# A change to a kernel

A Trainium2 kernel in raw Bass. Each change is traced through the code before it is run; then its result is given, and at the end why.

## The inputs

From the reference program:

~~~python
D_MODEL = 1024
BATCH = 1
SEQ = 256
DEPTH = 2
GRID_W = 64
HEAD_DIM = 128
ATTN_WIDTH = D_MODEL
N_HEADS = ATTN_WIDTH // HEAD_DIM
N_KV_HEADS = 2
GROUP = N_HEADS // N_KV_HEADS
KV_WIDTH = N_KV_HEADS * HEAD_DIM
Q_BLOCK = 128
ROPE_THETA = 10000.0
ROPE_HALF = HEAD_DIM // 2
POOL_WINDOWS = (2, 4, 8, 16)
N_POOL_GROUPS = 4
POOL_WIDTH = D_MODEL // 2
POOL_GROUP_DIM = POOL_WIDTH // N_POOL_GROUPS
IN_COLS = ATTN_WIDTH + 2 * KV_WIDTH + POOL_WIDTH + 2 * D_MODEL
N_PEER_HEADS = 8
PEER_QUERY_DIM = 512
SUBKEY_DIM = PEER_QUERY_DIM // 2
N_KEYS = 128
N_EXPERTS = N_KEYS * N_KEYS
PEER_TOPK = 16
TOKEN_BLOCK = 128
N_ADA = 6
EPS = 1e-6
DEPTH_2 = 4
N_MIXERS = 3
HEAD_DIM_2 = 64
ROT_DIM = HEAD_DIM_2 // 4
ROPE_THETA_2 = 500000.0
NORM_EPS = 1e-6
D_FF = 4 * D_MODEL
DIFF_HEADS = D_MODEL // (2 * HEAD_DIM_2)
DIFF_QK_WIDTH = DIFF_HEADS * 2 * HEAD_DIM_2
DIFF_V_DIM = 2 * HEAD_DIM_2
DIFF_IN = 2 * DIFF_QK_WIDTH + DIFF_HEADS * DIFF_V_DIM
DENSE_Q_BLOCK = 128
MOBA_TOPK = 3
def setup_inputs(seed=0):
    out = dict(first_inputs(seed))
    for name, value in second_inputs(seed + 1).items():
        if name != "x":
            out[name + "_2"] = value
    return out
def setup_inputs(seed=0):
    import zlib
    import numpy as np
    out = dict(_drawn_inputs(seed))
    spreads = {}
    factors = {'q_norm_w': 8.0,
     'k_norm_w': 8.0,
     'pool_scale': 2.972,
     'mlp_norm_g_2': 3.204,
     'diff_lam_q2_2': 4.059,
     'diff_subln_g_2': 3.852,
     'swa_b_in_2': 25.668,
     'swa_sinks_2': 18.377,
     'final_norm_g_2': 7.86}
    for name, (base, spread) in spreads.items():
        noise = np.random.default_rng([zlib.crc32(name.encode()), seed]).standard_normal(out[name].shape)
        drawn = base * np.exp(spread * noise) if base else spread * noise
        out[name] = __import__('jax').numpy.asarray(drawn.astype(out[name].dtype))
    for name, factor in factors.items():
        out[name] = (out[name] * factor).astype(out[name].dtype)
    return out
~~~

## The kernel

This version passes the check below. Parts that the changes do not touch are left out, as marked.

~~~python
from contextlib import ExitStack
import concourse.bass as bass
import numpy as np
from concourse import mybir
F32 = mybir.dt.float32
F32R = mybir.dt.float32r
I32 = mybir.dt.int32
U32 = mybir.dt.uint32
ALU = mybir.AluOpType
ACT = mybir.ActivationFunctionType
AX = mybir.AxisListType.X
P = 128
D = 1024
S = 256
NT = S // P
KC = D // P
UC = 512
RING = 4
RING2 = 2
NPC = 4
# ... lines 21 to 42 left out
SWA_UNITS = [(D, 256), (0, UC), (UC, 256), (UC + 256, 256)]
# ... lines 44 to 47 left out
COFF = {}
# ... lines 49 to 53 left out
def const_table():
    t = np.zeros((P, CW), np.float32)
    def put(name, a):
        lo, hi = COFF[name]
        t[:, lo:hi] = a.reshape(P, hi - lo)
# ... lines 59 to 71 left out
    for w in POOL_WINDOWS:
        lo = np.clip(tok - w // 2, 0, S)
        hi = np.clip(tok + w // 2, 0, S)
        m = ((k >= lo[:, None]) & (k < hi[:, None])) / (hi - lo)[:, None].astype(np.float64) - np.eye(S)
# ... lines 76 to 104 left out
GQA = Mixer(8, 1, 128, 1280, 4, 4, 10, 128.0 ** -0.5, "zero")
# ... lines 106 to 112 left out
class Counts:
    def __init__(self, ring=RING):
        self.ring = ring
        self.unit = 0
# ... lines 117 to 125 left out
        self.slot = [0] * ring
    def next_slot(self):
        s = self.unit % self.ring
        self.unit += 1
        self.slot[s] += 1
# ... lines 131 to 138 stand in the diff
        ("ada", 10), ("ada", 11), ("mix", 3)]
SUM_AT = {u: q for q, u in enumerate(SUMS)}
def unit_table():
    at, n = {}, [0] * RING
    for u, slot in FIRST_UNITS + LATER_UNITS:
        n[slot] += 1
# ... lines 145 to 151 stand in the diff
INS2 = ["positions_2", "attn_norm_g_2", "mlp_norm_g_2", "diff_w_in_2", "diff_w_out_2",
        "diff_lam_q1_2", "diff_lam_k1_2", "diff_lam_q2_2", "diff_lam_k2_2", "diff_subln_g_2",
        "moba_w_in_2", "moba_w_out_2", "swa_w_in_2", "swa_b_in_2", "swa_sinks_2", "swa_w_out_2",
        "mlp_w_up_2", "mlp_w_down_2", "final_norm_g_2"]
def program(nc, T, out):
    with ExitStack() as ctx:
        def sb(name, shape, dt=F32):
            return ctx.enter_context(nc.sbuf_tensor(name, shape, dt))
        def sem(name):
            return ctx.enter_context(nc.semaphore(name))
        ctx.enter_context(nc.allow_non_contiguous_dma(reason="small parameter vectors"))
        const = sb("const", [P, CRES])
        def cst(name):
            lo, hi = COFF[name]
            return const[:, lo:hi]
# ... lines 167 to 170 left out
        xT = sb("xT", [P, KC, S])
# ... lines 172 to 176 left out
        ring = sb("ring", [P, RING, KC, UC])
        vbuf_at = nc.sbuf_base
        vbuf = sb("vbuf", [P, GB, D])
        rowb = sb("rowb", [P, 2, D])
        prow = sb("prow", [P, P])
        pcol = sb("pcol", [P, P])
        modc = sb("modc", [P, 48])
        cact = sb("cact", [P, KC])
        aff = sb("aff", [P, 4, KC])
# ... lines 186 to 213 left out
        psT = ctx.enter_context(nc.psum_tensor("psT", [P, 2, 512], F32))
        psS = ctx.enter_context(nc.psum_tensor("psS", [P, 2, 512], F32))
# ... lines 216 to 225 left out
        skn = ring[:, 2, 0:2, :].rearrange("p j (q d) -> p j q d", q=2)
        m8 = prow
        wst = rowb[:, 0, :].rearrange("p (b g c) -> p b g c", b=2, g=TOPK)
# ... lines 229 to 232 left out
        ring3 = ring[:, 3, :, :].rearrange("p k n -> p (k n)")
        ring2 = ring[:, 2, 2:8, :].rearrange("p k n -> p (k n)")
# ... lines 235 to 244 left out
        def tr_bank(b):
            return (psT, psS)[b // 4 % 2][:, b // 2 % 2, :]
        def gqa_bank(b):
            return {8: psT[:, 0, :], 0: psT[:, 1, :], 2: psT[:, 0, :], 4: psT[:, 1, :], 6: psS[:, 1, :]}[b]
        def swa_bank(b):
            return {8: psS[:, 1, :], 0: psT[:, 0, :], 2: psT[:, 1, :], 4: lin[:, 2, :], 6: lin[:, 3, :]}[b]
# ... lines 251 to 264 left out
        mix_sums = modc[:, 0:4 * NMIX]
# ... lines 266 to 270 left out
        ws = split_tensor("weights_split", [P, NPC, 2, D], ring_at + 2 * 4 * KC * UC)
        xh = split_tensor("xT_high", [P, KC, S], xT_at)
        xl = split_tensor("xT_low", [P, KC, S], vbuf_at + 2 * 4 * D)
        xl1 = split_tensor("first_xT_low", [P, KC, S], tokb_at)
        a_s = split_tensor("act_split", [P, 2, 2, 4 * S], proj_at)
        def raw_unit(slot):
            if slot < 2:
                return ring[:, slot, :, :].rearrange("p k n -> p (k n)")
            return vbuf[:, 4 * slot - 8:4 * slot - 4, :].rearrange("p b d -> p (b d)")
# ... lines 280 to 288 left out
        def raw_piece(slot, p, kind, w):
            if kind == "block":
                return ring[:, slot, :, p * P:(p + 1) * P]
            return ring[:, slot, :, :].rearrange("p k n -> p (k n)")[:, p * w:(p + 1) * w]
        def part(p, which, kind, w):
            a = ws[:, p, which, 0:w]
            return a.rearrange("p (k n) -> p k n", k=KC) if kind == "block" else a
# ... lines 296 to 317 left out
        s_ada = sem("ada_done")
        acc_ready = sem("ada_partial_sums_ready")
# ... lines 320 to 359 left out
        rl_done = sem("relu_done")
        a_done = sem("mlp_act_ready")
        hi_ready = sem("piece_high_ready")
        lo_ready = sem("piece_low_ready")
        pc_used = sem("piece_used")
# ... lines 365 to 371 stand in the diff
        ahi_done = sem("act_high_ready")
        lam_e = sem("lambda_exponents")
        lam_x = sem("lambda_exps")
        rope_arg = sem("rope_args_ready")
        rope_cs = sem("rope_tables_ready")
        dchain = sem("dve_step")
# ... lines 378 to 383 left out
        cleared = [ld, sk_ld, mix_ld, [s_par, s_wide, s_poolw, x_ready, n_sq, n_rec, n_rstd,
                   xn_ready, tr_done, tr_used, lin_done, lin_used, p_tr, p_col, s_ada,
                   acc_ready, qk_ready, hn_sq, hn_rs, sc_done, sc_used, sm_max,
                   ex_done, pn_done, pt_copied, pt_done, pv_done, pv_used, pl_mm, pl_cp, tok_ready,
# ... lines 388 to 394 stand in the diff
            if alone and not isinstance(value, int):
                eng.sem_inc(waits_met, 1)
        def layer_end(eng, l):
# ... lines 398 to 400 left out
        @block.sync
        def _(sp):
            def unit(u, src, *free):
# ... lines 404 to 411 stand in the diff
                return w.rearrange("(k p) n -> p k n", p=P)[:, :, lo:lo + n]
            sp.dma_start(cact[:, :], T["c"].rearrange("a (k p) -> p (a k)", p=P)).then_inc(s_c, 16)
            for n in range(NMIX):
                if n == 2:
                    sp.dma_start(x[:, :, :], T["x"][0].rearrange("(t p) d -> p t d", p=P)).then_inc(s_const, 16)
                sp.dma_start(ring[:, n, :, :], cols_of(T["ada_w"][0], n * UC, UC)).then_inc(pre_ld[n], 16)
            sp.dma_start(const[:, :], T["consts"][:, 0:CRES]).then_inc(s_const, 16)
            sp.wait_ge(pre_acc, 1)
            sp.dma_start(ring[:, 0, :, :], cols_of(T["w_in"][0], 0, UC)).then_inc(in0_ld, 16)
            for l in range(DEPTH):
# ... lines 422 to 425 left out
                sp.dma_start(prow[72:76, :], T["pool_scale"][l].rearrange("(r j) -> r j", j=P)).then_inc(s_par, 16)
                def w_in(n, *free):
                    unit(("in", n), cols_of(T["w_in"][l], n * UC, UC), *free)
# ... lines 429 to 435 stand in the diff
                sp.dma_start(wrow[:, 0, :], T["q_norm_w"][l].rearrange("(a d) -> a d", a=1).to_broadcast([P, HD1])).then_inc(s_wide, 16)
                sp.dma_start(wrow[:, 1, :], T["k_norm_w"][l].rearrange("(a d) -> a d", a=1).to_broadcast([P, HD1])).then_inc(s_wide, 16)
                sp.dma_start(mixw[:, :, :], T["pool_mix_w"][l].rearrange("g c d -> c g d")).then_inc(s_wide, 16)
                for g in range(2):
                    lo = (3 * g + 2) * D
                    sp.dma_start(rowb[:, g, :], T["ada_b"][l][lo:lo + D].rearrange("(a d) -> a d", a=1).to_broadcast([P, D])).then_inc(s_wide, 16)
                w_in(1, pre_acc, 2)
                ada(5)
                w_in(2, *split(0))
                ada(6, *summed(4))
                w_in(3, *split(1))
                ada(7, *summed(5))
                w_in(4, *split(2))
# ... lines 449 to 462 stand in the diff
                    else:
                        wait_loop(sp, q_done, 2 * h - 2)
                    sp.dma_start(ring[:, j, :, :], cols_of(T["w_query"][l], h * UC, UC)
# ... lines 466 to 473 left out
                def mix_load(n, *free):
                    sp.wait_ge(*free)
                    for t in range(2):
# ... lines 477 to 482 stand in the diff
                ada(11, lin_done, 10)
                for j in range(2):
# ... lines 485 to 487 left out
                sp.wait_ge(s_ada, len(SUMS))
# ... lines 489 to 493 left out
                if l + 1 < DEPTH:
                    sp.wait_ge(v_free, NSET * 2 * PH)
                    sp.dma_start(ring[:, 0, :, :], cols_of(T["w_in"][l + 1], 0, UC)).then_inc(in0_ld, 16)
# ... lines 497 to 503 left out
            sp.dma_start(rowb[:, 0, :], T["final_norm_w"].rearrange("(a d) -> a d", a=1).to_broadcast([P, D])).then_inc(s_par, 16)
            sp.dma_start(rowb[:, 1, :], T["final_norm_g_2"].rearrange("(a d) -> a d", a=1).to_broadcast([P, D])).then_inc(s_par, 16)
# ... lines 506 to 512 left out
            for i, m in enumerate(MIXERS2):
# ... lines 514 to 522 left out
                def unit2(src, kc=KC, cols=UC):
                    slot, _ = C.next_slot()
                    if C.unit > RING2:
                        sp.wait_ge(lo_ready, NPC * (C.unit - RING2))
                    dst = ring[:, slot, :, :].rearrange("p k n -> p (k n)")[:, 0:kc * cols]
                    sp.dma_start(dst.rearrange("p (k n) -> p k n", k=kc), src).then_inc(ld[slot], 16)
                for lo, cols in units:
                    unit2(cols_of(w_in[slot], lo, cols), cols=cols)
                for n in range(2):
                    unit2(cols_of(w_o[slot], n * UC, UC))
# ... lines 533 to 536 left out
                u0 = C.unit
                with sp.Fori(0, 3) as r:
                    for k, src in enumerate((down[2 * r], up[2 * r + 2], down[2 * r + 1], up[2 * r + 3])):
                        wait_loop(sp, lo_ready, 16 * r + NPC * (u0 + k - RING2 + 1))
                        at = (u0 + k) % RING2
                        dst = ring[:, at, :, :].rearrange("p k n -> p (k n)")
                        sp.dma_start(dst.rearrange("p (k n) -> p k n", k=KC if k % 2 else 4), src).then_inc(ld[at], 16)
# ... lines 544 to 551 left out
        def _(pe):
            def tr_group(C, srcs):
                if C.tr >= 2:
                    pe.wait_ge(tr_used, C.tr - 1)
                for n, src in enumerate(srcs):
                    mm = pe.transpose(psT[:, C.tr % 2, n * P:(n + 1) * P], src, ident)
                mm.then_inc(tr_done, 1)
                C.tr += 1
            def tr_all(C, buf):
                for k in range(0, KC, 2):
# ... lines 562 to 598 left out
            def swa_columns(C, b):
                for n in range(4):
                    blk, t = b + n // 2, n % 2
                    src = xn[:, t, (blk - 8) * P:(blk - 7) * P] if b == 8 else proj[:, t, blk * P:(blk + 1) * P]
                    mm = pe.transpose(swa_bank(b)[:, n * P:(n + 1) * P], src, ident)
# ... lines 604 to 609 left out
            def first_linear(C, n, at):
                pair = 2 * (n % 2)
                if n >= 2:
# ... lines 613 to 619 stand in the diff
                        for k in (2 * p, 2 * p + 1):
                            tok = slice(t * P, (t + 1) * P)
                            w = [ws[:, p, q, (k % 2) * UC:(k % 2 + 1) * UC] for q in range(2)]
                            mm = three(lin[:, pair + t, :], (xh[:, k, tok], xl1[:, k, tok]), w, k == 0, k == KC - 1)
                    mm.then_inc(*((pc_used, 1) if p < NPC - 1 else (lin_done, 1)))
                C.lin += 1
            def gqa_columns(C, b, free=None):
                if free is not None:
                    pe.wait_ge(tr_used, free)
                for n in range(4):
                    blk, t = b + n // 2, n % 2
                    mm = pe.transpose(gqa_bank(b)[:, n * P:(n + 1) * P], proj[:, t, blk * P:(blk + 1) * P], ident)
                mm.then_inc(tr_done, 1)
                C.tr += 1
            def attention(C, m, v_piece=None, late=None):
# ... lines 635 to 637 left out
                for i in range(m.nsub + 4):
# ... lines 639 to 642 left out
                    if i < m.nsub:
                        g = C.sc + i
                        qb, kb, lo, hi = m.score_operands(i)
                        if g >= 2:
                            pe.wait_ge(sc_used, g - 1)
                        for t in range(NT):
                            n = m.keys(t)
                            mm = pe.matmul(psS[:, g % 2, t * S:t * S + n], qkT[lo:hi, qb, t * P:(t + 1) * P],
                                           qkT[lo:hi, kb, 0:n], start=True, stop=True)
# ... lines 652 to 684 left out
            def mix_sum(n, first=False):
                q = n if first else SUM_AT["mix", n]
                acc = ada_acc[:, q % 2, :]
                pe.wait_ge(pre_acc if first else acc_ready, q + 1)
                done = pre_sum if first else s_ada
                for j in range(4):
                    mm = pe.matmul(psS[:, 0, 256 + 4 * n + j:256 + 4 * n + j + 1], acc[:, j * P:(j + 1) * P],
                                   cst("iota")[:, 1:2], start=True, stop=True, skip_group_check=True)
                mm.then_inc(done, 1)
            def ada_sum(n):
                q = SUM_AT["ada", n]
                pe.wait_ge(acc_ready, q + 1)
                acc = ada_acc[:, q % 2, :]
                row = {4: psS[:, 1, :], 5: psT[:, 1, :], 10: psS[:, 1, :], 11: psS[:, 1, :]}
                if n in row:
                    mm = pe.matmul(row[n], ones, acc, start=True, stop=True)
                else:
                    for j in range(4):
                        mm = pe.matmul(psS[:, 0, 4 * n + j:4 * n + j + 1], acc[:, j * P:(j + 1) * P], ones[:, 0:1],
                                       start=True, stop=True)
                mm.then_inc(s_ada, 1)
# ... lines 706 to 708 left out
            with pe.Fori(0, DEPTH) as l:
# ... lines 710 to 714 left out
                def sums_in(n):
                    def at(p):
                        if p == 2 and 1 <= n < 5:
                            ada_sum(3 + n)
                        if p == 3 and n == 7:
                            ada_sum(8)
                    return at
                for n in range(8):
                    first_linear(C, n, sums_in(n))
                    if n == 4:
                        pe.wait_ge(gate_read, 1)
                        pe.wait_ge(lin_used, 4)
                        for g in range(NPG):
                            for kt in range(NT):
                                lo = COFF["pool"][0] + (g * NT + kt) * S
                                mm = pe.matmul(psT[:, g // 2, (g % 2) * S:(g % 2 + 1) * S],
                                               proj[:, kt, 1536 + g * P:1536 + (g + 1) * P], const[:, lo:lo + S],
# ... lines 732 to 738 left out
                                           start=True, stop=True)
                        mm.then_inc(pl_mm, 1)
                pe.wait_ge(pl_cp, 2)
# ... lines 742 to 748 stand in the diff
                attention(C, GQA)
                pe.wait_ge(pt_copied, C.out)
                pe.wait_ge(pv_used, 4)
# ... lines 752 to 757 left out
                def heads_at(k):
                    if k % 2 == 0:
                        pe.wait_ge(tr_used, tr0 + k // 2 + 1)
# ... lines 761 to 771 stand in the diff
                    pe.wait_ge(ld[slot], landed)
                    linear_by_k(C, xT, KC, ring[:, slot, :, :], heads_at if n == 0 else first_mixes)
                tr1 = C.tr
# ... lines 775 to 781 stand in the diff
                        token_group(1)
                def rest_merged(k):
                    if k % 2 == 0:
# ... lines 785 to 792 left out
                for n in range(2):
                    slot, landed = UNIT_AT["w", n]
                    pe.wait_ge(ld[slot], landed)
                    linear_by_k(C, xT, KC, ring[:, slot, :, :], rest_merged if n == 0 else last_sums)
# ... lines 797 to 799 left out
                def query_keys(h, j):
# ... lines 801 to 805 left out
                    for q in range(2):
                        for c in range(2):
                            mm = pe.transpose(psS[:, 1, (2 * q + c) * NKEY:(2 * q + c + 1) * NKEY],
# ... lines 809 to 811 left out
                def query_rows(h, j, part):
                    b = (2, 3, 0, 1)[part]
                    if part == 0:
                        wait_loop(pe, sk_used, h + 1)
                    if part == 2:
                        wait_loop(pe, q_used, 2 * h + 1)
                    for k in range(KC):
                        mm = pe.matmul(psS[:, 1, (b % 2) * S:(b % 2 + 1) * S], ring[:, j, k, b * P:(b + 1) * P],
                                       xT[:, k, :], start=(k == 0), stop=(k == KC - 1))
                    if part % 2:
                        mm.then_inc(q_done, 1)
                def key_scores(h):
                    wait_loop(pe, q_used, 2 * h + 2)
                    for t in range(NT):
                        for q in range(2):
                            for c in range(2):
                                mm = pe.matmul(psS[:, 1, (2 * t + q) * NKEY:(2 * t + q + 1) * NKEY],
# ... lines 829 to 864 left out
                for h in range(2):
                    query_keys(h, h)
                    for half in range(2):
                        query_rows(h, h, 2 * half)
                        query_rows(h, h, 2 * half + 1)
                        if h == 0:
                            for k in range(0, KC, 4):
# ... lines 872 to 909 left out
            def linear_piece(cols, p):
# ... lines 911 to 913 left out
                pe.wait_ge(lo_ready, NPC * C.unit + p + 1)
# ... lines 915 to 921 left out
                mm.then_inc(pc_used, 1)
# ... lines 923 to 925 left out
            for i, m in enumerate(MIXERS2):
# ... lines 927 to 975 left out
                def up(n, b, q0):
                    if not (isinstance(n, int) and n + ub < 2):
                        wait_loop(pe, rl_done, n + (ub - 1))
                    for p in range(NPC):
                        wait_loop(pe, lo_ready, q0 + (p + 1))
# ... lines 981 to 984 left out
                        mm.then_inc(pc_used, 1)
                def first_up(q0):
                    if ub:
                        pe.wait_ge(rl_done, ub - 1)
                    for kh in range(2):
                        for p in range(NPC):
                            if kh == 0:
                                pe.wait_ge(lo_ready, q0 + p + 1)
# ... lines 993 to 998 left out
                            if kh == 1:
                                mm.then_inc(pc_used, 1)
                            elif p == 1:
                                row_groups(C, 2, lin1 + 1)
                def down(n, b, q0):
                    wait_loop(pe, a_done, n + (ub + 1))
                    for p in range(NPC):
                        wait_loop(pe, lo_ready, q0 + (p + 1))
# ... lines 1007 to 1011 left out
                        mm.then_inc(pc_used, 1)
                def last_down(n, b, q0):
                    pe.wait_ge(a_done, n + (ub + 1))
                    for half in range(2):
                        for p in range(NPC):
                            pe.wait_ge(lo_ready, q0 + (p + 1))
# ... lines 1018 to 1021 left out
                            if half == 1:
                                mm.then_inc(pc_used, 1)
# ... lines 1024 to 1043 left out
        def _(act):
            chain = [0]
            def link(ins):
                chain[0] += 1
                ins.then_inc(achain, 1)
                act.wait_ge(achain, chain[0])
# ... lines 1050 to 1102 left out
            with act.Fori(0, DEPTH) as l:
# ... lines 1104 to 1107 left out
                def first_high(n, p):
# ... lines 1109 to 1113 left out
                    if n:
                        act.wait_ge(*((pc_used, 3 * (n - 1) + p + 1) if p < NPC - 1 else (lin_done, n)))
                    act.activation(part(p, 0, "flat", D), raw_unit(slot)[:, p * D:(p + 1) * D], ACT.Copy).then_inc(hi_ready, 1)
                for p in range(NPC):
                    first_high(0, p)
                for p in range(NPC):
                    act.wait_ge(xf_ready, p + 1)
                    act.activation(xh[:, 2 * p:2 * p + 2, :].rearrange("p k s -> p (k s)"),
                                   xT_full(p).rearrange("p k s -> p (k s)"), ACT.Copy).then_inc(xh_ready, 1)
                for n in range(8):
# ... lines 1124 to 1135 left out
                    if n == 2:
# ... lines 1137 to 1142 left out
                        a.then_inc(hd_sq, 1)
# ... lines 1144 to 1157 left out
                def query_copies(h):
                    wait_loop(act, sk_done, h + 1)
                    act.activation(skT.rearrange("p a k -> p (a k)"), psS[:, 1, :], ACT.Copy).then_inc(sk_used, 1)
                    for half in range(2):
                        wait_loop(act, q_done, 2 * h + half + 1)
                        lo = 2 - 2 * half
                        act.activation(qTx[:, lo:lo + 2, :].rearrange("p a s -> p (a s)"), psS[:, 1, :], ACT.Copy).then_inc(q_used, 1)
# ... lines 1165 to 1176 left out
                act.wait_ge(tr_used, 6 * KC // 2 + 1)
# ... lines 1178 to 1215 left out
            def high_at(slot, landed, q0, kind, w, first=False, pieces=range(NPC)):
                if pieces[0] == 0:
                    wait_loop(act, ld[slot], landed)
                for p in pieces:
                    if not first:
                        wait_loop(act, pc_used, q0 + (p + 1 - NPC))
                    act.activation(part(p, 0, kind, w), raw_piece(slot, p, kind, w), ACT.Copy).then_inc(hi_ready, 1)
# ... lines 1223 to 1233 left out
            def xT_high(C, gains, k0=0, k1=KC):
                for k in range(k0, k1, 2):
# ... lines 1236 to 1242 left out
                    a.then_inc(xh_ready, 1)
                    C.tr += 1
            for i, m in enumerate(MIXERS2):
# ... lines 1246 to 1252 left out
                def projected(n, done):
                    act.wait_ge(pc_used, done)
# ... lines 1255 to 1285 left out
                def relu(n, b):
                    wait_loop(act, pc_used, (2 * n - 1) * NPC + (q + NPC) if not isinstance(n, int) else q + (NPC if n == 0 else 2 * n * NPC))
                    if not (isinstance(n, int) and n + ub < 2):
                        wait_loop(act, a_done, n + (ub - 1))
                    act.activation(rl(b), (psS, psT)[b][:, :, :].rearrange("p b n -> p (b n)"), ACT.Relu).then_inc(rl_done, 1)
# ... lines 1291 to 1323 left out
        def _(dve):
            chain = [0]
            def link(ins):
                chain[0] += 1
                ins.then_inc(dchain, 1)
                dve.wait_ge(dchain, chain[0])
# ... lines 1330 to 1357 left out
            def tr_copy(C, dst, scale=None, shift=None, bank=None):
                dve.wait_ge(tr_done, C.tr + 1)
                for b in range(2):
                    src = (psT[:, C.tr % 2, :] if bank is None else bank)[:, b * S:(b + 1) * S]
# ... lines 1362 to 1374 left out
            def residual_unit(C, gates, n):
                dve.wait_ge(lin_done, C.lin + 1)
                pair = 2 * (C.lin % 2)
                for t in range(NT):
                    xs = x[:, t, n * UC:(n + 1) * UC]
                    tmp = xn[:, t, n * UC:(n + 1) * UC]
                    link(dve.tensor_tensor(tmp, lin[:, pair + t, :], gates[:, n * UC:(n + 1) * UC], ALU.mult))
                    ins = dve.tensor_tensor(xs, xs, tmp, ALU.add)
                ins.then_inc(lin_used, 1)
                C.lin += 1
                if n == 1:
                    dve.wait_ge(lin_used, C.lin)
                    dve.sem_inc(x_ready, 1)
                    C.x += 1
            def low_at(slot, q0, kind, w, pieces=range(NPC)):
                for p in pieces:
                    wait_loop(dve, hi_ready, q0 + (p + 1))
                    dve.tensor_tensor(part(p, 1, kind, w), raw_piece(slot, p, kind, w), part(p, 0, kind, w).bitcast(F32),
                                      ALU.subtract).then_inc(lo_ready, 1)
# ... lines 1394 to 1423 left out
            def xT_low(C, gains, k0=0, k1=KC):
                for k in range(k0, k1, 2):
                    C.xh += 1
                    dve.wait_ge(xh_ready, C.xh)
# ... lines 1428 to 1440 left out
            def gqa_columns(C, m, b):
                tr_copy(C, lambda c: qkT[:, b + c, :], None if b == 8 else (lambda c: m.scale), bank=gqa_bank(b))
            def swa_columns(C, m, b):
                tr_copy(C, lambda c: qkT[:, b + c, :], None if b == 8 else (lambda c: m.scale), bank=swa_bank(b))
            def attention(C, m, after=None, beside=None):
                for i in range(m.nsub + 4):
                    if beside is not None:
                        beside(i)
                    if i < m.nsub:
# ... lines 1450 to 1453 left out
                        for t in range(NT):
                            n = m.keys(t)
                            mask = cst(m.mask)[:, t * S:t * S + n]
                            ins = dve.tensor_tensor_reduce(sm[:, g % 2, t, 0:n], psS[:, g % 2, t * S:t * S + n], mask, -1.0, 3e38,
                                                           ALU.add, ALU.min, smax[:, g % 2, t:t + 1])
# ... lines 1459 to 1476 left out
            def head_squares(o):
                for t in range(NT):
                    sl = tokb[:, t, o * P:(o + 1) * P]
                    ins = dve.tensor_tensor_reduce(xn[:, t, o * P:(o + 1) * P], sl, sl, 1.0, 0.0, ALU.mult, ALU.add,
# ... lines 1481 to 1491 left out
            def shares(C, m, i):
                dve.wait_ge(ex_done, C.sc + i + 2)
                if m is SWA:
                    link(dve.tensor_tensor(esum[:, i:i + 2, :], esum[:, i:i + 2, :], esink[:, i:i + 2, :], ALU.add))
                link(dve.reciprocal(rsum[:, i:i + 2, :], esum[:, i:i + 2, :]))
            def probs(C, m, o):
# ... lines 1498 to 1503 left out
                for t in range(NT):
                    n = m.keys(t)
                    ins = dve.scalar_tensor_tensor(out=pr[:, o % 2, t, 0:n], in0=pair_exp(2 * o + 1, t)[:, 0:n], scalar=r[:, t:t + 1],
                                                   in1=pair_exp(2 * o, t)[:, 0:n], op0=ALU.mult, op1=ALU.add)
                ins.then_inc(pn_done, 1)
            def first_low(n, p):
                slot = UNIT_AT["in", n][0] if n else 0
                dve.wait_ge(hi_ready, NPC * n + p + 1)
                dve.tensor_tensor(part(p, 1, "flat", D), raw_unit(slot)[:, p * D:(p + 1) * D], part(p, 0, "flat", D).bitcast(F32),
                                  ALU.subtract).then_inc(lo_ready, 1)
            def first_xT(C, g):
                dve.wait_ge(tr_done, C.tr + 1)
                for b in range(2):
                    k = 2 * g + b
                    ins = dve.tensor_scalar(xT_full(g)[:, b, :], psT[:, C.tr % 2, b * S:(b + 1) * S], aff[:, 0, k:k + 1],
                                            modc[:, k:k + 1], ALU.mult, ALU.add)
# ... lines 1520 to 1522 left out
                dve.sem_inc(xf_ready, 1)
            def first_xT_low(g):
                dve.wait_ge(xh_ready, g + 1)
                dve.tensor_tensor(xl1[:, 2 * g:2 * g + 2, :].rearrange("p k s -> p (k s)"), xT_full(g).rearrange("p k s -> p (k s)"),
                                  xh[:, 2 * g:2 * g + 2, :].rearrange("p k s -> p (k s)").bitcast(F32), ALU.subtract).then_inc(xl_ready, 1)
            def partial_sums(acc, w, ready, half=None):
                if half != 1:
                    link(dve.tensor_scalar(acc, w[0], cact[:, 0:1], None, ALU.mult))
                for k in {None: range(1, KC), 0: range(1, KC // 2), 1: range(KC // 2, KC)}[half]:
                    ins = dve.scalar_tensor_tensor(out=acc, in0=w[k], scalar=cact[:, k:k + 1], in1=acc,
                                                   op0=ALU.mult, op1=ALU.add)
                    if k < KC - 1:
                        link(ins)
                    else:
                        ins.then_inc(ready, 1)
# ... lines 1538 to 1544 stand in the diff
                        dve.wait_ge(s_ada, q - 1)
                partial_sums(ada_acc[:, q % 2, :], [src[:, k, :] for k in range(KC)], acc_ready, half)
            def next_mix_unit(n):
                q = SUM_AT["mix", n]
# ... lines 1549 to 1562 stand in the diff
                link(dve.tensor_tensor(row, row, src, ALU.add))
            dve.memset(base_f[:, :], 0.0).then_inc(pchain, 1)
            dve.wait_ge(pchain, 1)
            dve.wait_ge(s_cact, 1)
            for n in range(NMIX):
# ... lines 1568 to 1570 left out
                partial_sums(ada_acc[:, n % 2, :], [ring[:, n, k, :] for k in range(KC)], pre_acc)
            dve.wait_ge(s_const, 32)
            dve.wait_ge(pre_sum, NMIX)
            link(dve.tensor_copy(mix_sums[:, :], psS[:, 0, 256:256 + 4 * NMIX]))
            restart_chain()
            with dve.Fori(0, DEPTH) as l:
                C = Counts()
                chain[0] = 0
                dve.wait_ge(p_tr, 1)
# ... lines 1580 to 1586 stand in the diff
                first_xT(C, 1)
                first_xT_low(0)
                first_low(0, 1)
                first_xT(C, 2)
                first_xT_low(1)
# ... lines 1592 to 1602 stand in the diff
                    ada_unit(4 + n, 1)
                    lows(n + 1, 2)
                dve.wait_ge(hd_sq, 1)
                r = st[:, 24:44]
                link(dve.tensor_scalar(r, r, 1.0 / P, EPS, ALU.mult, ALU.add))
# ... lines 1608 to 1610 left out
                gate_row(0, 0, psS[:, 1, :])
                gate_row(0, 1, psT[:, 1, :])
                dve.sem_inc(gate_read, 1)
# ... lines 1614 to 1623 left out
                def rotate(t, r):
# ... lines 1625 to 1634 left out
                    dve.tensor_tensor(x1, tt[0], tt[1], ALU.subtract)
                    link(dve.tensor_tensor(x2, tt[2], tt[3], ALU.add))
# ... lines 1637 to 1643 left out
                rotate(1, 0)
                lows(7, 0)
                rotate(1, 1)
# ... lines 1647 to 1664 stand in the diff
                    pair = 2 * (C.lin % 2)
                    half = n % 2
                    cols = slice(half * UC, (half + 1) * UC)
                    gc = (2048 if n < 2 else 3072) + half * UC
                    for t in range(NT):
                        to = tokb[:, t, cols] if n < 2 else pool_tmp[:, t, :]
                        ins = dve.tensor_tensor(to, lin[:, pair + t, :], proj[:, t, gc:gc + UC], ALU.mult)
                    ins.then_inc(lin_used, 1)
                    C.lin += 1
                    if n >= 2:
                        dve.wait_ge(lin_used, C.lin)
                        for t in range(NT):
                            ins = dve.tensor_tensor(tokb[:, t, cols], tokb[:, t, cols], pool_tmp[:, t, :], ALU.add)
                        ins.then_inc(merged_ready, 1)
                        for k in range(4 * half, 4 * half + 4, 2):
# ... lines 1680 to 1692 stand in the diff
                norm(C)
                tr_all(C, aff[:, 1, :], modc[:, 24:32])
                dve.wait_ge(s_ada, len(SUMS))
                link(dve.tensor_copy(mix_sums[:, :], psS[:, 0, 256:256 + 4 * NMIX]))
                dve.sem_inc(u_free, GB)
                def top16(src, work, n, v, iu):
                    link(dve.max(v[:, 0:8], src))
                    link(dve.max_index(iu[:, 0:8], v[:, 0:8], src))
                    link(dve.match_replace(work, v[:, 0:8], src, -3e38))
                    link(dve.max(v[:, 8:16], work))
                    link(dve.max_index(iu[:, 8:16], v[:, 8:16], work))
                def topk(h, j, t):
                    for part in range(4):
                        topk_part(h, j, t, part)
                def topk_part(h, j, t, part):
                    cb = NT * j + t
                    restart_chain()
                    if t == 0 and part == 0:
                        wait_loop(dve, ps_done, h + 1)
                        link(dve.tensor_copy(topb[:, :, 0, :], psS[:, 1, :].rearrange("p (a n) -> p a n", n=NKEY)))
                        dve.sem_inc(ps_used, 1)
                    if part < 2:
                        q = part
# ... lines 1716 to 1724 left out
                    if part == 2:
                        link(dve.tensor_copy(idxf[:, :, :], idxu[:, :, :]))
                        link(dve.tensor_tensor(m(0), down(vals[:, 0, :]), along(vals[:, 1, :]), ALU.add))
# ... lines 1728 to 1735 left out
                    for q in range(2):
                        link(dve.tensor_tensor(m(2 + q), down(posfl[:, q, :]), along(cst("iota")), ALU.is_equal))
                        link(dve.tensor_tensor(m(4 + q), m(2 + q), along(idxf[:, q, :]), ALU.mult))
                        link(dve.tensor_reduce(posfl[:, 2 + q, :], m(4 + q), AX, ALU.add))
                    link(dve.scalar_tensor_tensor(out=posfl[:, 0, :], in0=posfl[:, 2, :], scalar=float(NKEY), in1=posfl[:, 3, :],
                                                  op0=ALU.mult, op1=ALU.add))
                    link(dve.tensor_scalar(posfl[:, 1, :], posfl[:, 0, :], base_f[:, 0:1], None, ALU.add))
# ... lines 1743 to 1754 left out
                def dots(h, j, t, ahead=True, ranked=True, plan=None):
                    if plan is None:
                        plan = [[(h + 1, 1 - j, t, part)] if ranked else [] for part in range(4)]
# ... lines 1758 to 1760 left out
                    for k in range(TOPK):
                        n = 16 * cb + k
                        wait_loop(dve, u_ld[n % GB], l * LANDED + (h - j) * 64 + 16 * (n // GB + 1))
                        dve.tensor_tensor_reduce(ubuf[:, n % GB, :], ubuf[:, n % GB, :], x_row, 1.0, 0.0,
                                                 ALU.mult, ALU.add, hdot[:, cb, k:k + 1]).then_inc(h_ready, 1)
                        if k in (3, 7, 11):
                            for part in plan[k // 4]:
                                topk_part(*part)
# ... lines 1769 to 1778 left out
                    for part in plan[3]:
                        topk_part(*part)
# ... lines 1781 to 1842 left out
            dve.tensor_copy(pcol[:, 0:80], psT[:, 0, 0:80]).then_inc(p_col, 1)
# ... lines 1844 to 1870 left out
            for i, m in enumerate(MIXERS2):
# ... lines 1872 to 1889 left out
                if m is SWA:
                    dve.wait_ge(n_rstd, i + 2)
                    def projected(n, done):
                        lo, w = SWA_UNITS[n]
                        dve.wait_ge(pc_used, done)
# ... lines 1895 to 1912 left out
                    projected(1, NPC * (C.unit - 1))
# ... lines 1914 to 1917 left out
                    projected(2, NPC * (C.unit - 1))
# ... lines 1919 to 1934 left out
                q0 = NPC * C.unit
                o_slot, _ = C.next_slot()
                def after(n):
                    if n < 3:
                        low_at(o_slot, q0, "flat", D, range(n, n + 1 + (n == 2)))
# ... lines 1940 to 1949 left out
                if m is DIFF:
                    head_squares(m.nout - 1)
                    link(dve.tensor_scalar(st[:, 24:40], st[:, 24:40], 1.0 / P, EPS, ALU.mult, ALU.add))
# ... lines 1953 to 1961 left out
                xT_low(C, None if m is not DIFF else pcol[:, 64 + 8 * slot:72 + 8 * slot])
                low(C)
                u = C.unit
                residual_half(C, 0, (pc_used, NPC * (u - 1)))
                low_with_xT(C, pcol[:, 32 + 8 * i:40 + 8 * i], lambda: residual_half(C, 1, (pc_used, NPC * u)), 3, "block")
                row_stats(C)
                ub = i * 8
                def square(n, b):
                    wait_loop(dve, rl_done, n + (ub + 1))
                    dve.tensor_tensor(rl(b), rl(b), rl(b), ALU.mult).then_inc(sq_done, 1)
                def act_low(n, b):
                    wait_loop(dve, ahi_done, n + (ub + 1))
                    dve.tensor_tensor(a_s[:, b, 1, :], rl(b), a_s[:, b, 0, :].bitcast(F32), ALU.subtract).then_inc(a_done, 1)
                q = NPC * (C.unit - 1)
# ... lines 1976 to 1980 left out
                with dve.Fori(0, 3) as r:
                    for b in range(2):
                        n = 2 * r + (b + 1)
                        q0 = 16 * r + (q + (2 + 2 * b) * NPC)
                        low_at(s2[0], q0, "flat", D)
# ... lines 1986 to 1992 left out
                q0 = NPC * C.unit
                s7, _ = C.next_slot()
                low_at(s7, q0, "flat", D, range(0, 2))
                act_low(7, 1)
                low_at(s7, q0, "flat", D, range(2, NPC))
                residual_half(C, 0, (lin_done, i + 1), st[:, 2:4])
            residual_half(C, 1, (pc_used, NPC * C.unit), st[:, 2:4])
            row_stats(C)
            dve.wait_ge(n_rstd, DEPTH2 + 2)
            for t in range(NT):
                link(dve.scalar_tensor_tensor(out=xn[:, t, :], in0=x[:, t, :], scalar=st[:, 4 + t:5 + t], in1=rowb[:, 1, :],
                                              op0=ALU.mult, op1=ALU.mult))
            dve.sem_inc(xn_ready, 2)
        @block.gpsimd
# ... lines 2007 to 2017 stand in the diff
                        wait_loop(pool, idx_ready, hbase * 2 + cb + 1)
                    if isinstance(hbase, int) and hbase == 0:
# ... lines 2020 to 2075 left out
~~~

## The check

Each version is built for the chip and then run in the instruction-level simulator with its race detector on. The run must end, and the outputs must be finite and agree with the reference within bounds. A version can fail by a data race, a semaphore race, a deadlock, NaN or inf, wrong values, a read of memory that it has not written, or a refusal by the build. The simulator fills memory that was never written with NaN and refuses most reads of bytes that still belong to an earlier tile.

## Change 1, to the kernel above

~~~diff
--- before.py
+++ after.py
@@ -131,8 +131,8 @@
         return s, 16 * self.slot[s]
 FIRST_UNITS = ([(("ada", 4), 2), (("in", 1), 1), (("ada", 5), 3), (("in", 2), 0), (("ada", 6), 2),
                 (("in", 3), 1), (("ada", 7), 3), (("in", 4), 0), (("in", 5), 1), (("ada", 8), 2), (("in", 6), 0),
-                (("ada", 9), 3), (("in", 7), 1)])
-LATER_UNITS = [(("o", 0), 0), (("o", 1), 1), (("w", 0), 2), (("w", 1), 3), (("ada", 10), 0), (("ada", 11), 1)]
+                (("in", 7), 1)])
+LATER_UNITS = [(("o", 0), 0), (("o", 1), 1), (("w", 0), 2), (("ada", 9), 3), (("w", 1), 3), (("ada", 10), 0), (("ada", 11), 1)]
 NMIX = 4
 QBASE = 5, 6
 SUMS = [("ada", 4), ("ada", 5), ("ada", 6), ("ada", 7), ("ada", 8), ("ada", 9), ("mix", 0), ("mix", 1), ("mix", 2),
@@ -145,7 +145,7 @@
         at[u] = (slot, 16 * n[slot])
     return at
 UNIT_AT = unit_table()
-FIRST_ADA = [("ada", n) for n in range(4, 10)]
+FIRST_ADA = [("ada", n) for n in range(4, 9)]
 INS1 = ["x", "c", "ada_w", "ada_b", "norm_mix_w", "w_in", "q_norm_w", "k_norm_w", "w_attn_o",
         "pool_mix_w", "pool_scale", "w_pool_o", "w_out", "norm_ffn_w", "w_query", "sub_keys",
         "expert_u", "expert_v", "final_norm_w"]
@@ -365,7 +365,6 @@
         xh_ready = sem("xT_high_ready")
         xf_ready = sem("first_xT_ready")
         xl_ready = sem("first_xT_low_ready")
-        lo3_ready = sem("last_piece_low_ready")
         hd_sq = sem("head_squares_summed")
         gate_read = sem("first_gate_rows_read")
         sq_done = sem("relu_squared")
@@ -388,7 +387,7 @@
                    merged_ready, sk_done, sk_used, q_done, q_used, ps_done, ps_used,
                    idx_ready, u_free, v_free, h_ready, xr_ready, gate_ready, gelu_ready,
                    s_m8, ri_ready, it_done, it_used, rw_ready, wt_done, wst_ready,
-                   rl_done, a_done, hi_ready, lo_ready, pc_used, xh_ready, xf_ready, xl_ready, lo3_ready, hd_sq, gate_read,
+                   rl_done, a_done, hi_ready, lo_ready, pc_used, xh_ready, xf_ready, xl_ready, hd_sq, gate_read,
                    dchain, achain]]
         def wait_loop(eng, s, value, alone=False):
             eng.wait_ge(s, value)
@@ -404,8 +403,6 @@
                 slot, _ = UNIT_AT[u]
                 if free:
                     sp.wait_ge(*free)
-                    if free[0] is lo_ready:
-                        sp.wait_ge(lo3_ready, free[1] // 3)
                 sp.dma_start((raw_unit(slot) if u[0] == "in" or u in FIRST_ADA else ring[:, slot, :, :].rearrange("p k n -> p (k n)"))
                              .rearrange("p (k n) -> p k n", k=KC), src).then_inc(ld[slot], 16)
             def cols_of(w, lo, n):
@@ -429,7 +426,7 @@
                 def ada(n, *free):
                     unit(("ada", n), cols_of(T["ada_w"][l], n * UC, UC), *free)
                 def split(n):
-                    return lo_ready, 3 * (n + 1)
+                    return lo_ready, NPC * (n + 1)
                 def summed(n):
                     return acc_ready, SUM_AT["ada", n] + 1
                 ada(4)
@@ -449,14 +446,13 @@
                 w_in(5, *split(3))
                 ada(8, *summed(6))
                 w_in(6, *split(4))
-                ada(9, *summed(7))
                 w_in(7, *split(5))
                 unit(("o", 0), cols_of(T["w_attn_o"][l], 0, UC), *split(6))
                 unit(("o", 1), cols_of(T["w_attn_o"][l], UC, UC), *split(7))
                 sp.wait_ge(*summed(8))
                 sp.dma_start(poolw, T["w_pool_o"][l].rearrange("(k p) n -> p k n", p=P)).then_inc(s_poolw, 16)
                 unit(("w", 0), cols_of(T["w_out"][l], 0, UC), lin_done, 8)
-                unit(("w", 1), cols_of(T["w_out"][l], UC, UC))
+                ada(9)
                 def query_load(h, j, first):
                     if first:
                         sp.wait_ge(*summed(10 + j))
@@ -477,6 +473,7 @@
                         sp.dma_start(mix_at[n % 2][t], cols_of(T["ada_w"][1 - l], n * UC, UC)[:, 4 * t:4 * t + 4, :]).then_inc(mix_ld[n % 2], 16)
                 mix_load(0, pv_done, GQA.nout)
                 mix_load(1, pv_done, GQA.nout)
+                unit(("w", 1), cols_of(T["w_out"][l], UC, UC), *summed(9))
                 mix_load(2, acc_ready, SUM_AT["mix", 0] + 1)
                 ada(10, lin_done, 9)
                 mix_load(3, acc_ready, SUM_AT["mix", 1] + 1)
@@ -613,7 +610,7 @@
                     pe.wait_ge(lin_used, n - 1)
                 for p in range(NPC):
                     at(p)
-                    pe.wait_ge(*((lo_ready, 3 * n + p + 1) if p < NPC - 1 else (lo3_ready, n + 1)))
+                    pe.wait_ge(lo_ready, NPC * n + p + 1)
                     if n == 0:
                         pe.wait_ge(xl_ready, p + 1)
                     for t in range(NT):
@@ -742,7 +739,6 @@
                 pe.wait_ge(qk_ready, 1)
                 gqa_columns(C, 8)
                 gqa_columns(C, 0)
-                ada_sum(9)
                 for i in range(3):
                     gqa_columns(C, 2 + 2 * i, C.tr - 1 if i < 2 else None)
                 pe.wait_ge(lin_used, C.lin)
@@ -761,11 +757,15 @@
                     elif k < 4:
                         token_group(2 + k // 2)
                 def first_mixes(k):
-                    if k == 2:
+                    if k == 0:
+                        ada_sum(9)
+                    if k == 4:
                         mix_sum(0)
                         mix_sum(1)
                 def last_sums(k):
-                    if k == 2:
+                    if k == 0:
+                        ada_sum(10)
+                    if k == 6:
                         ada_sum(11)
                 for n in range(2):
                     slot, landed = UNIT_AT["o", n]
@@ -775,7 +775,6 @@
                 def first_merged(k):
                     if k == 0:
                         mix_sum(2)
-                        ada_sum(10)
                     if k == 2:
                         pe.wait_ge(merged_ready, 1)
                         token_group(0)
@@ -1538,7 +1537,7 @@
             def ada_unit(n, half=None):
                 q = SUM_AT["ada", n]
                 slot, landed = UNIT_AT["ada", n]
-                src = raw_unit(slot).rearrange("p (k n) -> p k n", k=KC)
+                src = raw_unit(slot).rearrange("p (k n) -> p k n", k=KC) if n < 9 else ring[:, slot, :, :]
                 if half != 1:
                     dve.wait_ge(ld[slot], landed)
                     if q >= 2:
@@ -1549,14 +1548,18 @@
                 dve.wait_ge(mix_ld[n % 2], 32 * (n // 2 + 1))
                 dve.wait_ge(s_ada, q - 1)
                 partial_sums(ada_acc[:, q % 2, :], [mix_at[n % 2][k // 4][:, k % 4, :] for k in range(KC)], acc_ready)
-            def mod_columns(a, w):
-                lo = 24 * a
-                if a:
-                    dve.wait_ge(s_ada, SUM_AT["ada", 9] + 1)
-                sums = psS[:, 0, lo:lo + 16] if a else mix_sums[:, :]
-                link(dve.tensor_tensor(modc[:, lo:lo + 16], sums, pcol[:, lo:lo + 16], ALU.add))
-                link(dve.tensor_scalar(aff[:, a, :], modc[:, lo + 8:lo + 16], 1.0, None, ALU.add))
-                link(dve.tensor_tensor(aff[:, a, :], aff[:, a, :], pcol[:, w:w + 8], ALU.mult))
+            def mix_columns():
+                link(dve.tensor_tensor(modc[:, 0:16], mix_sums[:, :], pcol[:, 0:16], ALU.add))
+                link(dve.tensor_scalar(aff[:, 0, :], modc[:, 8:16], 1.0, None, ALU.add))
+                link(dve.tensor_tensor(aff[:, 0, :], aff[:, 0, :], pcol[:, 48:56], ALU.mult))
+            def ffn_columns():
+                dve.wait_ge(s_ada, SUM_AT["ada", 8] + 1)
+                link(dve.tensor_tensor(modc[:, 24:36], psS[:, 0, 24:36], pcol[:, 24:36], ALU.add))
+            def ffn_scale():
+                dve.wait_ge(s_ada, SUM_AT["ada", 9] + 1)
+                link(dve.tensor_tensor(modc[:, 36:40], psS[:, 0, 36:40], pcol[:, 36:40], ALU.add))
+                link(dve.tensor_scalar(aff[:, 1, :], modc[:, 32:40], 1.0, None, ALU.add))
+                link(dve.tensor_tensor(aff[:, 1, :], aff[:, 1, :], pcol[:, 56:64], ALU.mult))
             def gate_row(a, half, src):
                 dve.wait_ge(s_ada, SUM_AT["ada", 6 * a + 4 + half] + 1)
                 row = rowb[:, a, half * UC:(half + 1) * UC]
@@ -1580,7 +1583,7 @@
                 link(dve.memset(ones, 1.0))
                 dve.tensor_copy(pcol[:, 0:76], psT[:, 0, 0:76]).then_inc(p_col, 1)
                 dve.wait_ge(p_col, 1)
-                mod_columns(0, 48)
+                mix_columns()
                 norm(C)
                 first_low(0, 0)
                 first_xT(C, 0)
@@ -1592,11 +1595,11 @@
                 first_low(0, 2)
                 first_xT(C, 3)
                 first_xT_low(2)
+                first_low(0, 3)
                 first_xT_low(3)
                 def lows(n, p0):
                     first_low(n, p0)
-                    if p0 == 0:
-                        first_low(n, 1)
+                    first_low(n, p0 + 1)
                 for n in range(4):
                     ada_unit(4 + n, 0)
                     lows(n + 1, 0)
@@ -1647,18 +1650,18 @@
                 dve.sem_inc(qk_ready, 1)
                 lows(7, 2)
                 ada_unit(8)
-                ada_unit(9)
                 C.lin += 8
-                gqa_columns(C, GQA, 8)
-                gqa_columns(C, GQA, 0)
-                mod_columns(1, 56)
-                for b in (2, 4, 6):
+                for b in (8, 0, 2, 4):
                     gqa_columns(C, GQA, b)
+                ffn_columns()
+                gqa_columns(C, GQA, 6)
                 dve.wait_ge(lin_used, C.lin)
                 attention(C, GQA)
                 dve.wait_ge(pv_used, C.out)
                 tr_all(C)
+                ada_unit(9)
                 next_mix_unit(0)
+                ffn_scale()
                 next_mix_unit(1)
                 def merge(n):
                     dve.wait_ge(lin_done, C.lin + 1)
@@ -1680,13 +1683,13 @@
                             tr_copy(C, lambda b: xT[:, k + b, :])
                 merge(0)
                 next_mix_unit(2)
-                ada_unit(10)
                 merge(1)
                 merge(2)
+                merge(3)
+                ada_unit(10)
+                residual_unit(C, rowb[:, 0, :], 0)
                 gate_row(1, 0, psS[:, 1, :])
-                merge(3)
                 ada_unit(11)
-                residual_unit(C, rowb[:, 0, :], 0)
                 next_mix_unit(3)
                 gate_row(1, 1, psS[:, 1, :])
                 residual_unit(C, rowb[:, 0, :], 1)
@@ -2007,11 +2010,6 @@
         def _(pool):
             table = {"u": T["expert_u"].rearrange("l e d -> (l e) d"), "v": T["expert_v"].rearrange("l e d -> (l e) d")}
             with pool.Fori(0, DEPTH) as l:
-                for n in range(8):
-                    slot = UNIT_AT["in", n][0] if n else 0
-                    pool.wait_ge(hi_ready, NPC * n + NPC)
-                    pool.tensor_tensor(part(3, 1, "flat", D), raw_unit(slot)[:, 3 * D:4 * D], part(3, 0, "flat", D).bitcast(F32),
-                                       ALU.subtract).then_inc(lo3_ready, 1)
                 def u_rows(hbase, cb, g):
                     n = 16 * cb + 4 * g
                     if g == 0:
~~~

### Trace

1. The hunks, in order.
   - Unit tables: `("ada", 9)` moves from FIRST_UNITS to LATER_UNITS, slot 3, before `("w", 1)`. FIRST_ADA ends at 8.
   - `lo3_ready` goes, along with its clear and SP's extra wait on it. `split(n)` becomes `lo_ready, NPC*(n+1)`.
   - SP: ada(9) follows the w0 load. The w1 load moves behind mix_load(1) and waits `summed(9)`.
   - PE: `first_linear` waits `NPC*n+p+1`. `ada_sum(9)` moves to `first_mixes` k=0, and mix sums 0 and 1 move from k=2 to k=4. `ada_sum(10)` moves to `last_sums` k=0, and `ada_sum(11)` to k=6.
   - DVE: `ada_unit` reads `ring[:, slot]` for n≥9. `mod_columns` splits into three functions. `first_low` piece 3 moves here, and ada units 9 and 10 and the gate rows are reordered.
   - Pool loses its piece-3 subtraction loop.

2. Slot counts. Slot 3 receives ada5 (16), ada7 (32), ada9 (48), w1 (64), in both the table and SP's issue order. Slot 0 (in2, in4, in6, o0, ada10) and slot 1 (in1, in3, in5, in7, o1, ada11) still hold 5 and 6 loads, so `QBASE = 5, 6` holds.

3. Could ada9 overwrite split weights? `weights_split` starts at `ring_at + 2*4*KC*UC` and takes 4·2·1024·4 = 32 KiB per partition, which is ring slots 2 and 3. The ada9 load sits behind `unit(("w", 0), ..., lin_done, 8)` on SP, so the eighth linear has already finished with it. The destination is `ring[:, 3]`, since ada9 left FIRST_ADA, and the new `n < 9 else ring[:, slot, :, :]` reads that same place. w1 reuses those bytes after `acc_ready` ≥ 6, the completion of the last partial sum of ada9. The names agree and the reuse is ordered.

4. Piece 3 on DVE. In trip 0, `first_low(0, 3)` waits hi_ready 4; ACT issues its four `first_high(0, p)` before any xT copy, so this closes. In trip 1, `first_low(1, 3)` waits hi_ready 8, ACT needs lin_done 1, and PE needs lo_ready 4, already given. PE at n=1, p=2 runs `ada_sum(4)`, needing acc_ready 1 from `ada_unit(4, 1)`, which precedes `lows(1, 2)`. In the last trip, `lows(7, 2)` brings lo_ready to 32, matching `split(7)` = 32. `ada_unit(8)` follows and `ada_sum(8)` at n=7, p=3 waits for it; q=4 asks only s_ada ≥ 3. There is no cycle. Pool's removed waits guarded only its own subtraction.

5. Sum order and acc halves. SUMS gives ada4..ada9 q=0..5, mix0..2 q=6..8, ada10 q=9, ada11 q=10, mix3 q=11. PE now issues ada9, mix0, mix1, mix2, ada10, ada11, still ascending. `ada_unit(9)` waits s_ada ≥ 4, so half 1 (last read by q=3) is free. `next_mix_unit(0)` needs s_ada ≥ 5, given by ada_sum(8). `ffn_scale` needs 6, given by ada_sum(9), and `next_mix_unit(1)` needs 6 too.

6. Deadlock around o1? PE at k=0 waits acc_ready 6. DVE gives it after `tr_all(C)`, which belongs to the o0 stage. At k=4 PE waits 7 and then 8, and DVE reaches 8 needing of s_ada only 6. SP's w1 wait of 6 precedes mix_load(2)'s 7. Later, `ada_unit(10)` needs s_ada 8 and follows merge(3), while PE asks acc_ready 10 at w1 k=0. `residual_unit(..., 0)` needs only w0. `gate_row(1, 0, ...)` reads psS bank 1 before `ada_unit(11)` raises acc_ready to 11, so `ada_sum(11)` cannot overwrite the row early. That chain runs through.

7. ffn_columns reads `psS[:, 0, 24:36]`. ada sums 6, 7, 8 write columns 24..35, and s_ada ≥ 5 covers them. Its linked read ends before `gqa_columns(C, GQA, 6)` on DVE. The scores in `attention` overwrite this bank and need all of qkT; PE's exact wait is in lines left out. During the read, PE's printed transposes use psT and psS bank 1, through `gqa_bank`.

8. ffn_scale reads `psS[:, 0, 36:40]`, written by `ada_sum(9)`. Are the values still there? `mix_sum(0)` writes column 256 onward, and ffn_scale precedes merge(0) on DVE. The bytes survive, and columns 32:40 give the same aff as before.

9. Can PE write psS bank 0 while ffn_scale reads it? DVE's order is:
   - `ada_unit(9)`: acc_ready 6
   - `next_mix_unit(0)`: acc_ready 7
   - `ffn_scale()`: waits s_ada ≥ 6, reads `psS[:, 0, 36:40]`
   - `next_mix_unit(1)`: acc_ready 8

   PE's order in o1 is:
   - `ada_sum(9)` at k=0: waits 6, s_ada becomes 6
   - matmuls k=0..3 into lin
   - at k=4, `mix_sum(0)`: its only printed wait is `pe.wait_ge(pre_acc if first else acc_ready, q + 1)` = 7
   - it then writes `psS[:, 0, 256:260]`

   acc_ready reaches 7 on the instruction just before ffn_scale's read. So mix_sum(0) is released at the moment that read becomes eligible, and nothing printed makes it follow the read. Only `mix_sum(1)`, at 8, is ordered after it.

10. Do disjoint columns excuse this? The Trainium skill's PSUM page says a TensorE write and a VectorE read on one bank and 32-partition quadrant collide even at disjoint columns; the hardware does not arbitrate and the reader mostly gets wrong data. Both accesses span all 128 partitions of bank 0. Moving the mix sums from k=2 to k=4 adds two k steps, not a semaphore. PE can finish k=0..3 while DVE is still in next_mix_unit(0)'s eight linked 512-column operations, and then sit waiting for 7. In the earlier order the corresponding read (`mod_columns(1, 56)`) was before attention, with no mix sum near it.

11. Remaining places. `ada_sum(9)` writing bank 0 at k=0 is safe against DVE, as acc_ready 6 comes after `tr_all`. The new operands are ordinary tensor_tensor forms with a single PSUM input. `mix_sum(2)` waits acc_ready 9, which follows ffn_scale.

12. Weighing. Counts, slots and waits for progress all close, and each value has its producer before its reader. The one fault found is the unordered pair in psS bank 0: ffn_scale's read against mix_sum(0)'s write, both enabled by the same step, in each layer. The forecast is a PSUM bank conflict reported as a data race. The doubt is whether the detector flags disjoint columns of one bank.

Verdict before the run: it fails with a data race (chance of passing: 30 in 100).

### Result

The version failed with a data race.

~~~text
PsumBankConflict: PSUM bank conflict (core 0): PE WRITE(psS) and the earlier DVE READ(psS) both use PSUM bank 6, partitions 0-31, and nothing orders them: the earlier instruction is DVE instruction #255 and engine PE is only synchronized with DVE instructions through #254.
Prior Instruction I-10075 : DVE TensorTensor wait:S[ada_done]>=6 out=[dt.float32@modc_set+36:[[48, 128], [1, 4]]] in=[dt.float32@psS_set+36:[[1024, 128], [1, 4]], dt.float32@pcol_set+36:[[128, 128], [1, 4]]] op=AluOpType.add  update:S[dve_step]++1
Current Instruction I-1496 :  PE Matmult wait:S[ada_partial_sums_ready]>=7 out=[dt.float32@psS_set+256:[[1024, 128], [1, 1]]] in=[dt.float32@const_set+3977:[[4136, 128], [1, 1]], dt.float32@rope_t_set:[[1024, 128], [1, 128]]] start_tensor_calc=True stop_tensor_calc=True tile_size=(128, 128) tile_position=(0, 0) 
~~~

## Trying a fix

Steps 9 and 10 found this fault: DVE #255, the TensorTensor waiting for ada_done 6, is ffn_scale's read of psS column 36; PE's Matmult at column 256, waiting for 7, is mix_sum(0). The repair must finish that bank 6 read before raising acc_ready to 7.

~~~diff
--- before.py
+++ after.py
@@ -1661,6 +1661,6 @@
                 tr_all(C)
                 ada_unit(9)
+                ffn_scale()
                 next_mix_unit(0)
-                ffn_scale()
                 next_mix_unit(1)
                 def merge(n):
~~~

ffn_scale now ends its linked read before next_mix_unit(0) raises acc_ready to 7, so all mix sums follow it. Its wait for s_ada 6 needs ada_sum(9), which needs only acc_ready 6 and the head columns already copied, so no cycle appears. No semaphore total or operand changes. What remains is a second fault hidden behind the first, around the moved ada10 and ada11 sums or in left-out waits; the printed orders there hold, which favours a pass. Chance of passing: 80 in 100.

The patched version passed the check.

The run confirms that reading first cures the fault; the patched version was not run on a chip. DVE gives up overlapping `next_mix_unit(0)` with its wait for `ada_sum(9)`. "The repair must finish that bank 6 read before raising acc_ready to 7" is too strong: a separate signal raised after the read, awaited by `mix_sum(0)`, would also order the pair. The forecast's "needs only acc_ready 6 and the head columns already copied" is also too short a list: before `ada_sum(9)` PE must pass `pe.wait_ge(ld[slot], landed)` for both `o` units, and SP issues those loads on lo_ready 28 and 32, which DVE has given by then. The no-cycle claim rested partly on PE waits in left-out lines.

## Why change 1 failed

The deciding rule, in the message and the Trainium skill's PSUM page, is that bank and partition quadrant count, not columns. In the passing kernel `mod_columns(1, 56)` read the bank before `attention` and before `next_mix_unit(0)`, so the release came after the read. By that page a chip raises `PSUM_COLLISION` if the accesses overlap in time, and the reader mostly gets wrong data, so `aff` could be corrupted; not run.

The trace in hindsight. The forecast of the trace was right, by the true cause. Step 9 decided it, and step 10 rightly took the rule to be the bank, not the columns.

Step 10 has one false count: "eight linked 512-column operations". `partial_sums` links seven; the eighth carries `then_inc(ready, 1)`. That does not affect the finding.

The result settles the doubt of step 12: the checker flags disjoint columns of one bank. Step 7 left the score wait to unprinted lines. The patched version has the same `ffn_columns` and passed, so no fault was reported there.

To carry over. When a VectorE read of a PSUM bank moves behind the increment that releases a TensorE write to that bank, check that if the two share a partition quadrant some wait still orders them, in either direction, even if the columns are disjoint. The write's own wait value, reached only after the read, is one such order.
